# A change to a kernel

A Trainium2 kernel in Tile. Each change is traced through the code before it is run; then its result is given, and at the end why.

## The inputs

From the reference program:

~~~python
D_MODEL = 1024
BATCH = 1
SEQ = 512
DEPTH = 2
POOL_GROUPS = 4
POOL_GROUP_DIM = D_MODEL // 16
POOL_WIDTH = POOL_GROUPS * POOL_GROUP_DIM
POOL_WINDOWS = (2, 4, 8, 16)
MLA_HEADS = 8
MLA_NOPE_DIM = D_MODEL // 16
MLA_ROPE_DIM = D_MODEL // 32
MLA_V_DIM = D_MODEL // 16
MLA_Q_RANK = 3 * D_MODEL // 8
MLA_KV_RANK = D_MODEL // 4
MLA_QK_DIM = MLA_NOPE_DIM + MLA_ROPE_DIM
MLA_WIDTH = MLA_HEADS * MLA_V_DIM
ROPE_THETA = 10000.0
Q_BLOCK = 128
LRU_WIDTH = D_MODEL // 4
LRU_HEADS = 4
LRU_HEAD_DIM = LRU_WIDTH // LRU_HEADS
CONV_WIDTH = 4
LRU_C = 8.0
N_BRANCH = 3
D_FF = 4 * D_MODEL
EPS = 1e-6
IN_POOL_END = POOL_WIDTH
IN_Q_END = IN_POOL_END + MLA_Q_RANK
IN_KV_END = IN_Q_END + MLA_KV_RANK + MLA_ROPE_DIM
IN_LRU_END = IN_KV_END + LRU_WIDTH
IN_COLS = IN_LRU_END + N_BRANCH * D_MODEL
HEAD_DIM = 128
BLOCK = 128
GRID_W = 64
NEG_INF = -1e30
RET_HEADS = D_MODEL // 256
RET_DK = 128
RET_DV = 256
RET_CHUNK = 128
RET_THETA = 10000.0
SWA_HEADS = D_MODEL // HEAD_DIM
def setup_inputs(seed=0):
    out = dict(first_inputs(seed))
    for name, value in second_inputs(seed + 1).items():
        if name != "x":
            out[name + "_2"] = value
    return out
def setup_inputs(seed=0):
    import zlib
    import numpy as np
    out = dict(_drawn_inputs(seed))
    spreads = {}
    factors = {'g_q': 8.0,
     'g_kv': 4.527,
     'b_lru_a': 8.0,
     'b_lru_x': 8.0,
     'b_gate': 8.0,
     'ret_norm_2': 2.884,
     'swa_q_norm_2': 8.0,
     'swa_k_norm_2': 8.0,
     'swa_sink_2': 8.0,
     'ax_q_norm_2': 8.0,
     'ax_k_norm_2': 8.0}
    for name, (base, spread) in spreads.items():
        noise = np.random.default_rng([zlib.crc32(name.encode()), seed]).standard_normal(out[name].shape)
        drawn = base * np.exp(spread * noise) if base else spread * noise
        out[name] = __import__('jax').numpy.asarray(drawn.astype(out[name].dtype))
    for name, factor in factors.items():
        out[name] = (out[name] * factor).astype(out[name].dtype)
    return out
~~~

## The kernel

This version passes the check below. Parts that the changes do not touch are left out, as marked.

~~~python
import contextlib
import math
import numpy as np
import concourse.bass as bass
import concourse.tile as tile
from concourse import mybir
F32 = mybir.dt.float32
F32R = mybir.dt.float32r
AF = mybir.ActivationFunctionType
ALU = mybir.AluOpType
AX = mybir.AxisListType
S = 512
D = 1024
P = 128
KD = D // P
FF = 4 * D
KF = FF // P
NB = S // P
EPS = 1e-6
NEG = -1e30
HM = 8
QK = 96
QR = 384
KVR = 256
ROPE = 32
POOL0, QL0, KV0, KR0, LRU0, GATE0 = 0, 256, 640, 896, 928, 1184
RH = 4
SWH = 8
GW = 64
AHEAD = 3
def _rng(a, n=P):
    return tuple(range(a, a + n))
def _gemm(name, l, cols, k0=0, nk=KD):
    return [(name, l, _rng((k0 + k) * P), tuple(cols)) for k in range(nk)]
def _pairs(cols):
    return tuple(tuple(cols[i:i + P]) for i in range(0, len(cols), P))
def slab_ckv(l, i):
    return _gemm("w_in", l, _rng(KV0 + P * i))
def slab_kr(l):
    kr = list(range(KR0, KR0 + 32))
    sw = kr[16:] + kr[:16]
    return _gemm("w_in", l, kr + sw + kr + sw)
def slab_in(l, c0):
    return _gemm("w_in", l, _rng(c0))
def q_cols(h):
    nope = list(range(h * QK, h * QK + 64))
    rp = list(range(h * QK + 64, h * QK + 96))
    sw = rp[16:] + rp[:16]
    return nope + rp + sw if h % 2 == 0 else rp + sw + nope
def slab_qup(l, n):
    out = []
    for t in range(8 * n, 8 * n + 8):
        h, k = divmod(t, 3)
        out.append(("w_q_up", l, _rng(k * P), tuple(q_cols(h))))
    return out
def slab_kn(l):
    out = []
    for j in range(HM // 2):
        cols = _rng(2 * j * P, 64) + _rng((2 * j + 1) * P, 64)
        for k in range(2):
            out.append(("w_kv_up", l, _rng(k * P), cols))
    return out
def slab_v(l):
    out = []
    for k in range(2):
        for j in range(4):
            cols = _rng(2 * j * P + 64, 64) + _rng((2 * j + 1) * P + 64, 64)
            out.append(("w_kv_up", l, _rng(k * P), cols))
    return out
def slab_diag(l):
    out = []
    for name in ("w_pool_grp", "w_lru_a", "w_lru_x"):
        for c in range(2):
            out.append((name, (l, 2 * c), "diag", None))
    return out + [None, None]
def slab_cat_a(l, n):
    out = []
    for d in (2 * n, 2 * n + 1):
        for k in range(2):
            out.append(("w_pool_proj", l, _rng(k * P), _rng(d * P)))
        for k in range(2):
            out.append(("w_lru_proj", l, _rng(k * P), _rng(d * P)))
    return out
def slab_cat_b(l, n):
    return [("w_mla_o", l, _rng(k * P), _rng(d * P)) for d in (2 * n, 2 * n + 1) for k in range(4)]
def slab_tok(name, l, c0, half):
    out = []
    for k in range(4 * half, 4 * half + 4):
        for j in range(2):
            out.append((name, l, _rng(k * P), _rng(c0 + j * P)))
    return out
def slab_out(name, l, k0, n):
    return [(name, l, _rng((k0 + k) * P), _rng(d * P)) for d in (2 * n, 2 * n + 1) for k in range(4)]
def ax_cols(c0):
    return [c0 + i for i in list(range(0, 32)) + list(range(64, 96)) + list(range(32, 64)) + list(range(96, 128))]
def ffn_plan(n1, n2, l):
    out = [_gemm(n1, l, _rng(f * P)) for f in range(9)]
    nf = 9
    for g in range(KF // 8):
        for d in range(KD):
            out.append(_gemm(n2, l, _rng(d * P), k0=8 * g))
            if nf < KF:
                out.append(_gemm(n1, l, _rng(nf * P)))
                nf += 1
    return out
R_Q, R_K, R_V, R_G, S_Q, S_K, S_V = 0, 512, 1024, 2048, 3072, 4096, 4352
# ... lines 107 to 151 left out
def vec_plan():
    at, n = {}, 0
    for name, w in (
        ("g_mix", 16), ("g_ffn", 16), ("g_q", 6), ("g_kv", 4), ("pool_scale", 4), ("conv_w", 16), ("conv_b", 4),
        ("b_lru_a", 4), ("b_lru_x", 4), ("b_gate", 48), ("g_final", 8), ("norm_mix_2", 16), ("norm_mlp_2", 16),
        ("ret_norm_2", 8), ("swa_q_norm_2", 1), ("swa_k_norm_2", 1), ("ax_q", 1), ("ax_k", 1),
        ("sink", 8), ("soft", 12),
    ):
        at[name] = n
        n += w
    return at, n
def const_tables():
    f = np.float32
    def angles(pos, dim, theta=10000.0):
        inv = f(theta) ** (-np.arange(0, dim, 2, dtype=f) / f(dim))
        return (pos.astype(f)[None, :] * inv.astype(f)[:, None]).astype(f)
# ... lines 168 to 170 left out
    rc, rs = np.concatenate([c, c]), np.concatenate([-s, s])
# ... lines 172 to 196 left out
    ret = np.concatenate([np.tile(np.cos(a), (2, 1)), np.concatenate([np.sin(a), -np.sin(a)])], axis=1)
    ar, ac = angles(pos // GW, 64), angles(pos % GW, 64)
    a = np.concatenate([ar, ac])
    ax = np.concatenate([np.tile(np.cos(a), (2, 1)), np.concatenate([np.sin(a), -np.sin(a)])], axis=1)
# ... lines 201 to 204 left out
def build(tc, a, upto=None):
    nc = tc.nc
    plan = slab_plan()
    V, NV = vec_plan()
    es = contextlib.ExitStack()
    def pool(name, bufs, stack=es, **kw):
        if kw.get("space") is None:
            kw["reuse_waits"] = "tile"
        return stack.enter_context(tc.tile_pool(name=name, bufs=bufs, **kw))
# ... lines 214 to 217 left out
    nrm = pool("nrm", 1)
    psp = pool("ps", 1, space=bass.MemoryType.PSUM)
    dram = pool("dr", 1, space=bass.MemoryType.DRAM)
    def ps(tag):
        t = psp.tile([P, S], F32, name="ps_" + tag, tag=tag, bufs={"acc": 4, "s": 2, "tr": 1, "o": 1}[tag])
        return t
    vec = cpool.tile([P, NV], F32, name="vec")
    nc.sync.dma_start(vec, a["vec"])
    def vc(name, i=0, n=1):
        return vec[:, V[name] + i:V[name] + i + n]
    slabs = {}
    pos = [0, 0]
    def fetch():
        i = pos[0]
        if i >= len(plan):
            return
        pos[0] += 1
        w = rawp.tile([P, 8, P], F32, name="w")
        nc.sync.dma_start(w, a["w"][i])
        h = hip.tile([P, 8, P], F32R, name="h")
        nc.scalar.activation(h, w, AF.Copy)
        lo = lop.tile([P, 8, P], F32R, name="lo")
        nc.vector.tensor_sub(lo, w, h.bitcast(F32))
        slabs[i] = (h, lo)
    def slab(want):
        i = pos[1]
        assert plan[i] == want, (i, plan[i][0], want[0])
        pos[1] += 1
        while pos[0] < min(len(plan), i + 1 + AHEAD):
            fetch()
        return slabs.pop(i)
    def mm3(out, w, x, first, last):
        nc.tensor.matmul(out, w[0], x[0], start=first, stop=False)
        nc.tensor.matmul(out, w[0], x[1], start=False, stop=False)
        nc.tensor.matmul(out, w[1], x[0], start=False, stop=last)
    def mul(out, x, y, eng=None):
        (eng or nc.vector).tensor_mul(out, x, y)
    def add(out, x, y, eng=None):
        (eng or nc.vector).tensor_add(out, x, y)
    def stt(out, x, s, y, op0=ALU.mult, op1=ALU.mult):
        nc.vector.scalar_tensor_tensor(out, x, s, y, op0=op0, op1=op1)
    def split(hi, lo, src, scale=None):
        if scale is None:
            nc.scalar.activation(hi, src, AF.Copy)
            nc.vector.tensor_sub(lo, src, hi.bitcast(F32))
        else:
            nc.scalar.activation(hi, src, AF.Copy, scale=scale)
            stt(lo, src, scale, hi.bitcast(F32), op1=ALU.subtract)
    onesf = cpool.tile([P, P], F32, name="onesf")
    nc.vector.memset(onesf, 1.0)
    ones = cpool.tile([P, P], F32R, name="ones")
    nc.vector.tensor_copy(ones, onesf)
    ident = cpool.tile([P, P], F32, name="ident")
    nc.sync.dma_start(ident, a["cst"][:, 3 * S:3 * S + P])
    xh = cpool.tile([P, KD, S], F32R, name="xh")
    xl = cpool.tile([P, KD, S], F32R, name="xl")
    def gemm(w, acc=None, k0=0, nk=KD, x=None):
        acc = acc if acc is not None else ps("acc")
        for k in range(nk):
            xx = (xh[:, k], xl[:, k]) if x is None else x(k)
            mm3(acc, (w[0][:, k0 + k], w[1][:, k0 + k]), xx, k == 0, k == nk - 1)
        return acc
    class Sum:
        def __init__(self, tag="ssq"):
            self.s = nrm.tile([P, S], F32, name=tag)
            self.n = 0
        def add(self, src, scale=None):
            dst = self.s if self.n == 0 else nrm.tile([P, S], F32, name="sq")
            if scale is None:
                nc.scalar.activation(dst, src, AF.Square)
            else:
                nc.scalar.activation(dst, src, AF.Square, scale=scale)
            if self.n:
                add(self.s, self.s, dst, nc.gpsimd)
            self.n += 1
        def spread(self):
            sp = nrm.tile([P, 2, S], F32R, name="ssp", bufs=1)
            split(sp[:, 0], sp[:, 1], self.s)
            t = ps("acc")
            nc.tensor.matmul(t, ones, sp[:, 0], start=True, stop=False)
            nc.tensor.matmul(t, ones, sp[:, 1], start=False, stop=True)
            return t
        def r2(self, n):
            t = self.spread()
            m = nrm.tile([P, S], F32, name="m")
            nc.vector.tensor_scalar(m, t, 1.0 / n, EPS, op0=ALU.mult, op1=ALU.add)
            r = nrm.tile([P, S], F32, name="r2b", bufs=2)
            nc.vector.reciprocal(r, m)
            return m, r
    def rsqrt(y, m, r, t):
        nc.scalar.activation(y, r, AF.Sqrt)
        nc.scalar.activation(t, y, AF.Square)
        stt(t, t, -0.5, m)
        stt(y, t, 1.5, y, op0=ALU.add)
        return y
    def root(mr, name="rb"):
        y = nrm.tile([P, S], F32, name=name)
        return rsqrt(y, mr[0], mr[1], nrm.tile([P, S], F32, name="sq"))
    def split_x(d, src, g):
        split(xh[:, d], xl[:, d], src, g)
    soft = cpool.tile([P, 12], F32, name="soft")
    soft4 = cpool.tile([P, 8], F32, name="soft4")
    with tc.tile_pool(name="sf", bufs=1) as sf:
        v = vc("soft", 0, 12)
        T = {n: sf.tile([P, 12], F32, name="sf_" + n) for n in ("ab", "e", "t", "w", "w2", "p")}
        stt(T["ab"], v, -1.0, v, op1=ALU.max)
        nc.scalar.activation(T["e"], T["ab"], AF.Exp, scale=-1.0)
        nc.vector.tensor_scalar_add(T["t"], T["e"], 2.0)
        nc.vector.reciprocal(T["t"], T["t"])
        mul(T["w"], T["e"], T["t"])
        mul(T["w2"], T["w"], T["w"])
        nc.vector.memset(T["p"], 1.0 / 21.0)
        mul(T["p"], T["p"], T["w2"])
        for k in range(9, 0, -1):
            stt(T["p"], T["p"], 1.0 / (2 * k + 1), T["w2"], op0=ALU.add)
        stt(T["p"], T["p"], 1.0, T["w"], op0=ALU.add)
        nc.vector.tensor_scalar(T["t"], v, -1.0, 0.0, op0=ALU.mult, op1=ALU.max)
        stt(soft, T["p"], 2.0, T["t"], op1=ALU.add)
    nc.vector.tensor_scalar_mul(soft4[:, 0:4], soft[:, 0:4], -8.0)
    nc.vector.tensor_scalar_mul(soft4[:, 4:8], soft[:, 0:4], 8.0)
    def ffn(n1, n2, l, xs, r2b, after):
        with contextlib.ExitStack() as st:
            yp = pool("y", 18, st)
            tp = pool("ft", 2, st)
            ys = {}
            def ff1(f):
                acc = gemm(slab(_gemm(n1, l, _rng(f * P))))
                t = tp.tile([P, S], F32, name="t")
                nc.scalar.activation(t, acc, AF.Relu)
                yf = tp.tile([P, S], F32, name="yf")
                mul(yf, t, t)
                y = yp.tile([P, 2, S], F32R, name="y")
                nc.scalar.activation(y[:, 0], t, AF.Square)
                nc.vector.tensor_sub(y[:, 1], yf, y[:, 0].bitcast(F32))
                ys[f] = y
            def ff2(g, d):
                w = slab(_gemm(n2, l, _rng(d * P), k0=8 * g))
                acc = gemm(w, x=lambda k: (ys[8 * g + k][:, 0], ys[8 * g + k][:, 1]))
                t = tp.tile([P, S], F32, name="t2")
                mul(t, acc, r2b)
                add(xs[d], xs[d], t, None if g == KF // 8 - 1 else nc.gpsimd)
            for f in range(9):
                ff1(f)
            nf = 9
            for g in range(KF // 8):
                for d in range(KD):
                    ff2(g, d)
                    if nf < KF:
                        ff1(nf)
                        nf += 1
                    if g == KF // 8 - 1:
                        after(d)
    xd = dram.tile([P, KD, S], F32, name="xd")
    md = dram.tile([P, KD, S], F32, name="md")
    def mixer1(l, rb, xsrc, xs, mkpool):
        outer, late = contextlib.ExitStack(), contextlib.ExitStack()
        latp = pool("lat", 1, late)
        ckv, qlat, vt = [], [], []
        tabq = []
        for nm in ("tabqe", "tabqo"):
            tabq.append(latp.tile([P, S], F32, name=nm))
        maskt = latp.tile([P, S], F32, name="maskt")
        nc.sync.dma_start(maskt, a["cst"][:, 2 * S:3 * S])
        kp = latp.tile([P, 2, 2, S], F32R, name="kp")
        xx = lambda t: (lambda k: (t[k][:, 0], t[k][:, 1]))
        with contextlib.ExitStack() as st:
            ap = pool("pa", 1, st)
            cnt = ap.tile([P, 2, 17], F32, name="cnt")
            nc.sync.dma_start(cnt, a["cst"][:, 3 * S + 2 * P:].rearrange("p (c s) -> p c s", c=2))
            sel = ap.tile([P, P], F32, name="sel")
            nc.sync.dma_start(sel, a["cst"][:, 3 * S + P:3 * S + 2 * P])
            for j in range(2):
                nc.sync.dma_start(tabq[j], a["cst"][:, j * S:(j + 1) * S])
            def t(name="t", bufs=6):
                return ap.tile([P, S], F32, name=name, tag="t", bufs=8)
            def pair(name, bufs):
                return ap.tile([P, 2, S], F32R, name=name, bufs=bufs)
            PAD = 16
            us = []
            for i in range(4):
                u = ap.tile([P, PAD + S], F32, name="u", bufs=4)
                nc.gpsimd.memset(u[:, 0:PAD], 0.0)
                acc = gemm(slab(slab_in(l, (LRU0, LRU0 + P, POOL0, POOL0 + P)[i])))
                mul(u[:, PAD:], acc, rb)
                us.append(u)
            wd = slab(slab_diag(l))
            lru, poolo = [], []
            cs, rs, iis = [], [], []
            for c in range(2):
                u = us[c]
                wv = lambda j: vc("conv_w", l * 8 + c * 4 + j)
                f = t("cv")
                nc.vector.tensor_scalar(f, u[:, PAD:], wv(3), vc("conv_b", 2 * l + c), op0=ALU.mult, op1=ALU.add)
                for j in range(3):
                    stt(f, u[:, PAD - 3 + j:PAD - 3 + j + S], wv(j), f, op1=ALU.add)
                cp = pair("cp", 2)
                split(cp[:, 0], cp[:, 1], f)
                cs.append((f, cp))
            for c in range(2):
                f, cp = cs[c]
                for j, (lst, nm) in enumerate(((rs, "b_lru_a"), (iis, "b_lru_x"))):
                    acc = ps("acc")
                    jj = 2 + 2 * j + c
                    mm3(acc, (wd[0][:, jj], wd[1][:, jj]), (cp[:, 0], cp[:, 1]), True, True)
                    g = t("ri")
                    nc.scalar.activation(g, acc, AF.Sigmoid, bias=vc(nm, 2 * l + c))
                    lst.append(g)
            for c in range(2):
                f, r, ii = cs[c][0], rs[c], iis[c]
                i4 = 2 * l + c
                th, av, w1 = t("th"), t("av"), t("w1")
                nc.scalar.activation(th, r, AF.Tanh, scale=soft4[:, 4 + i4:5 + i4])
                nc.scalar.activation(av, r, AF.Exp, scale=soft4[:, i4:i4 + 1])
                mul(w1, av, av)
                stt(th, w1, 1.0, th, op0=ALU.add)
                nc.scalar.activation(th, th, AF.Sqrt)
                mul(ii, ii, f)
                mul(ii, ii, th)
                nc.vector.tensor_tensor_scan(f, av, ii, 0.0, op0=ALU.mult, op1=ALU.add)
                lp = pair("lp", 2)
                split(lp[:, 0], lp[:, 1], f)
                lru.append(lp)
            for c in range(2):
                u = us[2 + c]
                cur, sh = u, 1
                res = {}
                n_lv = 2 if c == 0 else 4
                for lv in range(n_lv):
                    nx = ap.tile([P, PAD + S], F32, name="sh", bufs=3)
                    nc.gpsimd.memset(nx[:, 0:PAD], 0.0)
                    lo_p = 64 if lv == n_lv - 1 else 0
                    add(nx[lo_p:, PAD:], cur[lo_p:, PAD:], cur[lo_p:, PAD - sh:PAD - sh + S])
                    if lv == n_lv - 2:
                        low = nx
# ... lines 452 to 459 left out
                acc = ps("acc")
# ... lines 461 to 464 left out
            def latent(keys, gname, n, out, deferred):
                zs, sq = [], Sum()
                for i, k in enumerate(keys):
                    acc = gemm(slab(k))
                    z = ap.tile([P, S], F32, name="z", bufs=4)
                    mul(z, acc, rb)
                    zs.append(z)
                    sq.add(z)
                return zs, sq
            zs, sq = latent([slab_ckv(l, i) for i in range(2)], "g_kv", 2, ckv, False)
            rkv = root(sq.r2(KVR), "rk")
            for i in range(2):
                f = t("cn")
                stt(f, zs[i], vc("g_kv", 2 * l + i), rkv)
                pr = latp.tile([P, 2, S], F32R, name="ckv", bufs=2)
# ... lines 480 to 486 left out
            acc = ps("acc")
# ... lines 488 to 492 left out
            for i in range(3):
                pr = latp.tile([P, 2, S], F32R, name="qlat", bufs=3)
# ... lines 495 to 514 left out
        oT = [otp.tile([P, 2, S], F32R, name="oT", bufs=4) for _ in range(HM // 2)]
        zg = []
        with contextlib.ExitStack() as st:
# ... lines 518 to 520 left out
            for b in range(NB):
                acc = ps("acc")
# ... lines 523 to 529 left out
                pr = bp.tile([P, 2, S], F32R, name="vt", bufs=4)
# ... lines 531 to 534 left out
            for h in range(HM):
# ... lines 536 to 542 left out
                    acc = ps("acc")
# ... lines 544 to 547 left out
                acc = ps("acc")
                for k in range(3):
                    mm3(acc, qw[3 * h + k], xx(qlat)(k), k == 0, k == 2)
                f = bp.tile([P, S], F32, name="qf", bufs=1)
                mul(f, acc, tabq[e])
                q = bp.tile([P, 2, S], F32R, name="q", bufs=2)
                split(q[:, 0], q[:, 1], f)
                mx = bp.tile([P, NB], F32, name="mx", bufs=3)
                sm = bp.tile([P, NB], F32, name="sm", bufs=3)
                pt = []
                for b in range(NB):
# ... lines 559 to 565 left out
                    p = bp.tile([P, S], F32, name="p", bufs=5)
# ... lines 567 to 576 left out
                for kb in range(NB):
                    tr = ps("tr")
                    for b in range(kb, NB):
                        nc.tensor.transpose(tr[:, b * P:(b + 1) * P], pt[b][:, kb * P:(kb + 1) * P], ident)
                    pr = bp.tile([P, 2, S], F32R, name="pt", bufs=3)
# ... lines 582 to 594 left out
                z = xsp.tile([P, S], F32, name="zg", bufs=8)
# ... lines 596 to 598 left out
        with contextlib.ExitStack() as st:
            cp_ = pool("pc", 1, st)
            mg = []
            for d in range(KD):
                if d % 2 == 0:
                    wc = slab(slab_cat_b(l, d // 2))
                m0 = cp_.tile([P, S], F32, name="m0", bufs=3)
# ... lines 606 to 608 left out
                f = cp_.tile([P, S], F32, name="mf", bufs=3)
                mul(f, zg[d], yacc)
                add(f, f, m0)
                pr = cp_.tile([P, 2, S], F32R, name="mg", bufs=8)
                split(pr[:, 0], pr[:, 1], f)
                mg.append(pr)
            sq = Sum()
            for d in range(KD):
                xt = cp_.tile([P, S], F32, name="xt", bufs=3)
                nc.sync.dma_start(xt, xsrc[:, d])
                acc = gemm(slab(_gemm("w_out", l, _rng(d * P))), x=xx(mg))
                xs.append(xsp.tile([P, S], F32, name="zg", bufs=8))
                add(xs[d], acc, xt)
                split_x(d, xs[d], vc("g_ffn", 8 * l + d))
                sq.add(xs[d])
        outer.close()
        return sq.r2(D)
    def outproj(name, k0, ps_, xs, after=None):
        for n in range(4):
            w = slab(slab_out(name, 0, k0, n))
            for i in range(2):
                d = 2 * n + i
                acc = gemm(w, k0=4 * i, nk=4, x=lambda k: (ps_[k][:, 0], ps_[k][:, 1]))
                add(xs[d], xs[d], acc)
                if after:
                    after(d)
    def token_cols(dst, rb):
        for b in range(NB):
            t = nrm.tile([P, P], F32, name="tk", bufs=1)
            nc.vector.tensor_tensor_reduce(out=t, in0=rb[:, b * P:(b + 1) * P], in1=ident, op0=ALU.mult,
                                           op1=ALU.add, scale=1.0, scalar=0.0, accum_out=dst[:, b:b + 1])
    def values(sp, name, c0, rt, mk):
        w0, w1 = slab(slab_tok(name, 0, c0, 0)), slab(slab_tok(name, 0, c0, 1))
        out = []
        for b in range(NB):
            acc = ps("acc")[:, 0:256]
            for k in range(KD):
                w = (w0, w1)[k // 4]
                kk = 2 * (k % 4)
                wk = [w[i][:, kk:kk + 2].rearrange("p a b -> p (a b)") for i in range(2)]
                x0, x1 = xh[:, k, b * P:(b + 1) * P], xl[:, k, b * P:(b + 1) * P]
                nc.tensor.matmul(acc, x0, wk[0], start=k == 0, stop=False)
                nc.tensor.matmul(acc, x0, wk[1], start=False, stop=False)
                nc.tensor.matmul(acc, x1, wk[0], start=False, stop=k == KD - 1)
            v = mk()
            split(v[:, 0], v[:, 1], acc, rt[:, b:b + 1])
            out.append(v)
        return out
    def rope(mp, acc, tabs, out=None):
        t1 = mp.tile([P, S], F32, name="rp1", tag="rp", bufs=4)
        t2 = mp.tile([P, S], F32, name="rp2", tag="rp", bufs=4)
        mul(t1, acc, tabs[0])
        mul(t2[0:64], acc[64:P], tabs[1][64:P])
        mul(t2[64:P], acc[0:64], tabs[1][0:64])
        add(t1, t1, t2, nc.gpsimd)
        return t1
    def kscale(mp, acc, rb, r2b):
        sq = Sum()
        sq.add(acc)
        t = sq.spread()
        m = mp.tile([P, S], F32, name="ksc", bufs=1)
        stt(m, t, 1.0 / P, r2b)
        nc.vector.tensor_scalar_add(m, m, EPS)
        r, y, t = (mp.tile([P, S], F32, name="p", bufs=5) for _ in range(3))
        nc.vector.reciprocal(r, m)
        rsqrt(y, m, r, t)
        mul(m, y, rb)
        return m
    def qstats(mp, st_ps, i, acc):
        f = mp.tile([P, S], F32, name="qsf", bufs=1)
        nc.scalar.activation(f, acc, AF.Square)
        sp = mp.tile([P, 2, S], F32R, name="qsp", bufs=1)
        split(sp[:, 0], sp[:, 1], f)
        for b in range(NB):
            o = st_ps[:, 8 * i + 2 * b:8 * i + 2 * b + 2]
            nc.tensor.matmul(o, sp[:, 0, b * P:(b + 1) * P], ones[:, 0:2], start=True, stop=False)
            nc.tensor.matmul(o, sp[:, 1, b * P:(b + 1) * P], ones[:, 0:2], start=False, stop=True)
    def qscale(mp, st_ps, rt, r2t):
        qs = mp.tile([P, 4, NB], F32, name="qs", bufs=2)
        nc.vector.tensor_copy(qs, st_ps[:, 0:32].rearrange("p (h b t) -> p h b t", h=4, t=2)[:, :, :, 0])
        for i in range(4):
            stt(qs[:, i], qs[:, i], 1.0 / P, r2t)
        nc.vector.tensor_scalar_add(qs, qs, EPS)
        r, y, t = (mp.tile([P, 4, NB], F32, name=n) for n in ("qr", "qy", "qt"))
        nc.vector.reciprocal(r, qs)
        rsqrt(y, qs, r, t)
        for i in range(4):
            stt(qs[:, i], y[:, i], P ** -0.5, rt)
        return qs
    def attend(mp, q, k, v, vcol, qs, bias, sink, oT, near):
        mx = mp.tile([P, NB], F32, name="mx", bufs=3)
        sm = mp.tile([P, NB], F32, name="sm", bufs=3)
        lohi = [(max(0, b - 1) * P, min(NB, b + 2) * P) if near else (0, S) for b in range(NB)]
        pt = []
        for b in range(NB):
# ... lines 704 to 710 left out
            p = mp.tile([P, S], F32, name="p", bufs=5)
            c = slice(b, b + 1)
            if near:
# ... lines 714 to 718 left out
                es = mp.tile([P, 1], F32, name="es", bufs=4)
# ... lines 720 to 730 left out
        for i, kb in enumerate(order):
            b0, b1 = (max(0, kb - 1), min(NB, kb + 2)) if near else (0, NB)
            tr = ps("tr")
            for b in range(b0, b1):
                c = kb * P - lohi[b][0]
                nc.tensor.transpose(tr[:, b * P:(b + 1) * P], pt[b][:, c:c + P], ident)
            pr = mp.tile([P, 2, S], F32R, name="pt", bufs=3)
            c0, c1 = b0 * P, b1 * P
            split(pr[:, 0, c0:c1], pr[:, 1, c0:c1], tr[:, c0:c1])
            f1 = c1
            if i == 0 and c1 < S:
# ... lines 742 to 746 left out
            nc.tensor.matmul(o[:, c0:c1], v0, pr[:, 1, c0:c1], start=False, stop=False)
            nc.tensor.matmul(o[:, c0:c1], v1, pr[:, 0, c0:c1], start=False, stop=i == NB - 1)
        split(oT[:, 0], oT[:, 1], o)
    def even(rb, r2b, xs, finish):
        e = "w_in_even_2"
        outer = contextlib.ExitStack()
        op = pool("eo", 1, outer)
        rt = op.tile([P, 2 * NB], F32, name="rt")
        token_cols(rt[:, 0:NB], rb)
        token_cols(rt[:, NB:], r2b)
        sw = []
        with contextlib.ExitStack() as st:
            mp = pool("sw", 1, st)
            ks = []
            for i in range(2):
                acc = gemm(slab(_gemm(e, 0, _rng(S_K + P * i))))
                m = kscale(mp, acc, rb, r2b)
                f = mp.tile([P, S], F32, name="kf", bufs=1)
                stt(f, acc, vc("swa_k_norm_2"), m)
                k = mp.tile([P, 2, S], F32R, name="k", bufs=2)
                split(k[:, 0], k[:, 1], f)
                ks.append(k)
            vs = values(mp, e, S_V, rt, lambda: mp.tile([P, 2, 256], F32R, name="v", bufs=4))
            for g in range(2):
                qq = []
                st_ps = ps("tr")
                for i in range(4):
                    acc = gemm(slab(_gemm(e, 0, _rng(S_Q + P * (4 * g + i)))))
                    q = mp.tile([P, 2, S], F32R, name="q", bufs=5)
                    split(q[:, 0], q[:, 1], acc, vc("swa_q_norm_2"))
                    qstats(mp, st_ps, i, acc)
                    qq.append(q)
                qs = qscale(mp, st_ps, rt[:, 0:NB], rt[:, NB:])
                for i in range(4):
                    h = 4 * g + i
                    bias = mp.tile([P, 384], F32, name="bias", bufs=2)
                    nc.sync.dma_start(bias, bias_view(h))
                    oT = mp.tile([P, 2, S], F32R, name="soT", bufs=6)
                    attend(mp, qq[i], ks[g], vs, P * g, qs[:, i], bias, vc("sink", h), oT, True)
                    sw.append(oT)
                    if h == 5:
                        outproj("w_out_even_2", 8, sw[0:4], xs)
            outproj("w_out_even_2", 12, sw[4:8], xs)
        with contextlib.ExitStack() as st:
            mp = pool("rt", 1, st)
            tab = mp.tile([P, 2, S], F32, name="tab")
            nc.sync.dma_start(tab, a["rope_ret"].rearrange("p (c s) -> p c s", c=2))
            for i in range(2):
                mul(tab[:, i], tab[:, i], rb)
            ys = []
            for h in range(RH):
                qk = []
                for c0 in (R_Q, R_K):
                    acc = gemm(slab(_gemm(e, 0, _rng(c0 + P * h))))
                    f = rope(mp, acc, (tab[:, 0], tab[:, 1]))
                    t = mp.tile([P, 2, S], F32R, name="rqk", bufs=3)
                    split(t[:, 0], t[:, 1], f)
                    qk.append(t)
                vs = values(mp, e, R_V + 256 * h, rt, lambda: mp.tile([P, 2, 256], F32R, name="rv", bufs=5))
                gs = []
                for i in range(2):
                    acc = gemm(slab(_gemm(e, 0, _rng(R_G + 256 * h + P * i))))
                    f = mp.tile([P, S], F32, name="gs", bufs=2)
# ... lines 810 to 812 left out
                dt = mp.tile([P, 896], F32, name="dt", bufs=1)
# ... lines 814 to 816 left out
                for jb in range(NB):
# ... lines 818 to 820 left out
                    f = mp.tile([P, S], F32, name="sf", bufs=2)
                    c = 384 - P * jb
                    stt(f, s, P ** -0.5, dt[:, c:c + S])
                    pr = mp.tile([P, 2, S], F32R, name="rs", bufs=2)
# ... lines 825 to 830 left out
                for i in range(2):
                    f = mp.tile([P, S], F32, name="of", bufs=2)
                    nc.scalar.activation(f, os_[i], AF.Copy)
                    sq.add(f)
                    of.append(f)
                rr = root(sq.r2(256), "rk")
                for i in range(2):
                    stt(of[i], of[i], vc("ret_norm_2", 2 * h + i), rr)
                    mul(of[i], of[i], gs[i])
                    y = mp.tile([P, 2, S], F32R, name="ry", bufs=5)
                    split(y[:, 0], y[:, 1], of[i])
                    ys.append(y)
                if h % 2:
                    outproj("w_out_even_2", 2 * (h - 1), ys[2 * (h - 1):2 * (h + 1)], xs, finish if h == 3 else None)
        outer.close()
    def odd(rb, r2b, xs, finish):
        o = "w_in_odd_2"
        with contextlib.ExitStack() as st:
            mp = pool("ax", 1, st)
            rt = mp.tile([P, 2 * NB], F32, name="rt")
            token_cols(rt[:, 0:NB], rb)
            token_cols(rt[:, NB:], r2b)
            tab = mp.tile([P, 2, S], F32, name="tab")
            nc.sync.dma_start(tab, a["rope_ax"].rearrange("p (c s) -> p c s", c=2))
            tk = [mp.tile([P, S], F32, name="p", bufs=5) for _ in range(2)]
            for i in range(2):
                nc.vector.tensor_scalar_mul(tk[i], tab[:, i], vc("ax_k"))
            for i in range(2):
                nc.vector.tensor_scalar_mul(tab[:, i], tab[:, i], vc("ax_q"))
            ks = []
            for i in range(2):
                acc = gemm(slab(_gemm(o, 0, ax_cols(D + P * i))))
                f = rope(mp, acc, tk)
                m = kscale(mp, acc, rb, r2b)
                mul(f, f, m)
                k = mp.tile([P, 2, S], F32R, name="k", bufs=2)
                split(k[:, 0], k[:, 1], f)
                ks.append(k)
            vs = values(mp, o, D + 256, rt, lambda: mp.tile([P, 2, 256], F32R, name="v", bufs=4))
            oTs = []
            for g in range(2):
                qq = []
                st_ps = ps("tr")
                for i in range(4):
                    acc = gemm(slab(_gemm(o, 0, ax_cols(P * (4 * g + i)))))
                    f = rope(mp, acc, (tab[:, 0], tab[:, 1]))
                    q = mp.tile([P, 2, S], F32R, name="q", bufs=5)
                    split(q[:, 0], q[:, 1], f)
                    qstats(mp, st_ps, i, acc)
                    qq.append(q)
                qs = qscale(mp, st_ps, rt[:, 0:NB], rt[:, NB:])
                if g == 1:
                    outproj("w_out_odd_2", 0, oTs[0:4], xs)
                for i in range(4):
                    oT = mp.tile([P, 2, S], F32R, name="aoT", bufs=5)
                    attend(mp, qq[i], ks[g], vs, P * g, qs[:, i], None, None, oT, False)
                    oTs.append(oT)
            outproj("w_out_odd_2", 4, oTs[4:8], xs, finish)
    dd = dram.tile([RH, P, 896], F32, name="dd")
    bd = dram.tile([SWH, P * 511], F32, name="bd")
    def bias_view(h):
        return bd[h, 127:127 + 510 * P].rearrange("(p c) -> p c", c=510)[:, 0:384]
    def tables():
        with contextlib.ExitStack() as st:
            tp = pool("tb", 1, st)
            df = tp.tile([P, 896], F32, name="df")
            nc.sync.dma_start(df, a["diff"])
            oh = tp.tile([33, 511], F32, name="oh")
            nc.sync.dma_start(oh, a["onehot"])
            t5 = tp.tile([33, SWH], F32, name="t5")
            nc.sync.dma_start(t5, a["t5"])
            for h in range(RH):
                f, g = tp.tile([P, 896], F32, name="df1", bufs=2), tp.tile([P, 896], F32, name="df2", bufs=2)
                nc.vector.tensor_scalar(f, df, 0.0, soft[:, 4 + h:5 + h], op0=ALU.max, op1=ALU.mult)
                nc.vector.tensor_scalar(g, df, 0.0, soft[:, 8 + h:9 + h], op0=ALU.min, op1=ALU.mult)
                nc.vector.tensor_sub(f, g, f)
                nc.scalar.activation(f, f, AF.Exp)
                nc.sync.dma_start(dd[h], f)
            for h in range(SWH):
                lt = tp.tile([33, P], F32, name="lt", bufs=2)
                nc.vector.tensor_scalar_mul(lt, onesf[0:33], t5[:, h:h + 1])
                acc = ps("tr")
                nc.tensor.matmul(acc[:, 0:511], lt, oh, start=True, stop=True)
                f = tp.tile([P, 511], F32, name="bt", bufs=2)
                nc.scalar.activation(f, acc[:, 0:511], AF.Copy)
                nc.sync.dma_start(bd[h].rearrange("(p c) -> p c", c=511), f)
    out = a["out"]
    def dump(xs):
        for d in range(KD):
            nc.sync.dma_start(out[:, d], xs[d])
    sq = Sum()
    with tc.tile_pool(name="x0", bufs=4) as x0:
        for d in range(KD):
            xt = x0.tile([P, S], F32, name="x0t")
            nc.sync.dma_start(xt, a["xT"][:, d])
            split_x(d, xt, vc("g_mix", d))
            sq.add(xt)
    mr = sq.r2(D)
    xsrc = a["xT"]
    for l in range(2):
        rb = root(mr)
        stx = contextlib.ExitStack()
        xs = []
        _, r2b = mixer1(l, rb, xsrc, xs, lambda: pool("xs%d" % l, 1, es if l == 1 else stx, side="right"))
        if l == 0:
            tables()
        if upto == ("mix", l):
            dump(xs)
            stx.close()
            es.close()
            return
        sq = Sum()
        if l == 0:
            def after(d):
                nc.sync.dma_start(xd[:, d], xs[d])
                split_x(d, xs[d], vc("g_mix", 8 + d))
                sq.add(xs[d])
            ffn("w_ff1", "w_ff2", l, xs, r2b, after)
            stx.close()
            xsrc = xd
            mr = sq.r2(D)
        else:
            gg = cpool.tile([P, KD], F32, name="gg")
            mul(gg, vc("g_final", 0, 8), vc("norm_mix_2", 0, 8))
            sg = Sum("rk")
            def after(d):
                split_x(d, xs[d], gg[:, d:d + 1])
                sq.add(xs[d])
                sg.add(xs[d], vc("g_final", d))
            ffn("w_ff1", "w_ff2", l, xs, r2b, after)
        if upto == ("ffn", l):
            dump(xs)
            es.close()
            return
    mr = sq.r2(D)
    r1b = root(mr, "ssq")
    t = sg.spread()
    m = nrm.tile([P, S], F32, name="m")
    stt(m, t, 1.0 / D, mr[1])
    nc.vector.tensor_scalar_add(m, m, EPS)
    r2b = nrm.tile([P, S], F32, name="r2b", bufs=2)
    nc.vector.reciprocal(r2b, m)
    rb = root((m, r2b))
    mul(r2b, r2b, mr[1])
    mul(rb, rb, r1b)
    for d in range(KD):
        stt(xs[d], xs[d], vc("g_final", d), r1b)
    if upto == "block1":
        dump(xs)
        es.close()
        return
    for l in range(2):
        sq = Sum()
        def finish(d):
            split_x(d, xs[d], vc("norm_mlp_2", 8 * l + d))
            sq.add(xs[d])
        (even if l == 0 else odd)(rb, r2b, xs, finish)
        _, r2f = sq.r2(D)
        if upto == ("mix2", l):
            dump(xs)
            es.close()
            return
        if l == 0:
            sq2 = Sum()
            def after(d):
                split_x(d, xs[d], vc("norm_mix_2", 8 + d))
                sq2.add(xs[d])
        else:
            def after(d):
                nc.sync.dma_start(out[:, d], xs[d])
        ffn("w_mlp_up_2", "w_mlp_down_2", l, xs, r2f, after)
        if upto == ("ffn2", l):
            dump(xs)
            es.close()
            return
        if l == 0:
            mr = sq2.r2(D)
            rb, r2b = root(mr), mr[1]
    assert pos[1] == len(plan)
    es.close()
def _chunks(v):
    return v.reshape(-1, P).T
def device_inputs(inp):
# ... lines 1014 to 1017 left out
    for i, sl in enumerate(plan):
        for j, b in enumerate(sl):
            if b is None:
                continue
            name, l, rows, cols = b
# ... lines 1023 to 1033 left out
    V, NV = vec_plan()
    vec = np.zeros((P, NV), np.float32)
    def put(name, val):
        vec[:, V[name]:V[name] + val.shape[1]] = val
# ... lines 1038 to 1052 left out
def kernel(**inputs):
# ... lines 1054 to 1057 left out
    args = {n: nc.dram_tensor(n, v.shape, mybir.dt.from_np(v.dtype), kind="ExternalInput").ap()
            for n, v in arrays.items()}
    args["out"] = nc.dram_tensor("out", (P, KD, S), F32, kind="ExternalOutput").ap()
# ... lines 1061 to 1066 left out
~~~

## The check

Each version is built for the chip and then run in the instruction-level simulator with its race detector on. The run must end, and the outputs must be finite and agree with the reference within bounds. A version can fail by a data race, a semaphore race, a deadlock, NaN or inf, wrong values, a read of memory that it has not written, or a refusal by the build. The simulator fills memory that was never written with NaN and refuses most reads of bytes that still belong to an earlier tile. Tile gives a tile its slot at its first write; tiles of one tag take their slots in the order in which the code first writes them, while other ready work may be reordered; a deadlock over slots is found when the kernel is built.

## Change 1, to the kernel above

~~~diff
--- before.py
+++ after.py
@@ -277,6 +277,13 @@
             xx = (xh[:, k], xl[:, k]) if x is None else x(k)
             mm3(acc, (w[0][:, k0 + k], w[1][:, k0 + k]), xx, k == 0, k == nk - 1)
         return acc
+    def gemm2(w0, w1):
+        accs = [ps("acc"), ps("acc")]
+        for ks in (range(KD - 1), (KD - 1,)):
+            for acc, w in zip(accs, (w0, w1)):
+                for k in ks:
+                    mm3(acc, (w[0][:, k], w[1][:, k]), (xh[:, k], xl[:, k]), k == 0, k == KD - 1)
+        return accs
     class Sum:
         def __init__(self, tag="ssq"):
             self.s = nrm.tile([P, S], F32, name=tag)
@@ -335,13 +342,14 @@
         stt(soft, T["p"], 2.0, T["t"], op1=ALU.add)
     nc.vector.tensor_scalar_mul(soft4[:, 0:4], soft[:, 0:4], -8.0)
     nc.vector.tensor_scalar_mul(soft4[:, 4:8], soft[:, 0:4], 8.0)
-    def ffn(n1, n2, l, xs, r2b, after):
+    def ffn(n1, n2, l, xs, sq, after):
         with contextlib.ExitStack() as st:
             yp = pool("y", 18, st)
             tp = pool("ft", 2, st)
             ys = {}
-            def ff1(f):
-                acc = gemm(slab(_gemm(n1, l, _rng(f * P))))
+            def ff1(f, acc=None):
+                if acc is None:
+                    acc = gemm(slab(_gemm(n1, l, _rng(f * P))))
                 t = tp.tile([P, S], F32, name="t")
                 nc.scalar.activation(t, acc, AF.Relu)
                 yf = tp.tile([P, S], F32, name="yf")
@@ -356,8 +364,12 @@
                 t = tp.tile([P, S], F32, name="t2")
                 mul(t, acc, r2b)
                 add(xs[d], xs[d], t, None if g == KF // 8 - 1 else nc.gpsimd)
+            w0 = slab(_gemm(n1, l, _rng(0)))
+            accs = gemm2(w0, slab(_gemm(n1, l, _rng(P))))
             for f in range(9):
-                ff1(f)
+                ff1(f, accs[f] if f < 2 else None)
+                if f == 2:
+                    _, r2b = sq.r2(D)
             nf = 9
             for g in range(KF // 8):
                 for d in range(KD):
@@ -369,7 +381,7 @@
                         after(d)
     xd = dram.tile([P, KD, S], F32, name="xd")
     md = dram.tile([P, KD, S], F32, name="md")
-    def mixer1(l, rb, xsrc, xs, mkpool):
+    def mixer1(l, getr, xsrc, xs, mkpool):
         outer, late = contextlib.ExitStack(), contextlib.ExitStack()
         latp = pool("lat", 1, late)
         ckv, qlat, vt = [], [], []
@@ -389,16 +401,23 @@
             for j in range(2):
                 nc.sync.dma_start(tabq[j], a["cst"][:, j * S:(j + 1) * S])
             def t(name="t", bufs=6):
-                return ap.tile([P, S], F32, name=name, tag="t", bufs=8)
+                return ap.tile([P, S], F32, name=name, tag="t", bufs=10)
             def pair(name, bufs):
                 return ap.tile([P, 2, S], F32R, name=name, bufs=bufs)
             PAD = 16
             us = []
+            w0 = slab(slab_in(l, LRU0))
+            accs = gemm2(w0, slab(slab_in(l, LRU0 + P)))
             for i in range(4):
                 u = ap.tile([P, PAD + S], F32, name="u", bufs=4)
                 nc.gpsimd.memset(u[:, 0:PAD], 0.0)
-                acc = gemm(slab(slab_in(l, (LRU0, LRU0 + P, POOL0, POOL0 + P)[i])))
-                mul(u[:, PAD:], acc, rb)
+                acc = accs[i] if i < 2 else gemm(slab(slab_in(l, POOL0 + P * (i - 2))))
+                if i == 2:
+                    rb = getr()
+                    for j in range(2):
+                        mul(us[j][:, PAD:], accs[j], rb)
+                if i >= 2:
+                    mul(u[:, PAD:], acc, rb)
                 us.append(u)
             wd = slab(slab_diag(l))
             lru, poolo = [], []
@@ -422,18 +441,23 @@
                     g = t("ri")
                     nc.scalar.activation(g, acc, AF.Sigmoid, bias=vc(nm, 2 * l + c))
                     lst.append(g)
+            ths, avs = [], []
             for c in range(2):
-                f, r, ii = cs[c][0], rs[c], iis[c]
-                i4 = 2 * l + c
-                th, av, w1 = t("th"), t("av"), t("w1")
-                nc.scalar.activation(th, r, AF.Tanh, scale=soft4[:, 4 + i4:5 + i4])
-                nc.scalar.activation(av, r, AF.Exp, scale=soft4[:, i4:i4 + 1])
-                mul(w1, av, av)
-                stt(th, w1, 1.0, th, op0=ALU.add)
-                nc.scalar.activation(th, th, AF.Sqrt)
-                mul(ii, ii, f)
-                mul(ii, ii, th)
-                nc.vector.tensor_tensor_scan(f, av, ii, 0.0, op0=ALU.mult, op1=ALU.add)
+                th = t("th")
+                nc.scalar.activation(th, rs[c], AF.Tanh, scale=soft4[:, 4 + 2 * l + c:5 + 2 * l + c])
+                ths.append(th)
+            for c in range(2):
+                av = t("av")
+                nc.scalar.activation(av, rs[c], AF.Exp, scale=soft4[:, 2 * l + c:2 * l + c + 1])
+                avs.append(av)
+                mul(rs[c], av, av)
+                stt(ths[c], rs[c], 1.0, ths[c], op0=ALU.add)
+                mul(iis[c], iis[c], cs[c][0])
+            for c in range(2):
+                nc.scalar.activation(ths[c], ths[c], AF.Sqrt)
+                mul(iis[c], iis[c], ths[c])
+                f = cs[c][0]
+                nc.vector.tensor_tensor_scan(f, avs[c], iis[c], 0.0, op0=ALU.mult, op1=ALU.add)
                 lp = pair("lp", 2)
                 split(lp[:, 0], lp[:, 1], f)
                 lru.append(lp)
@@ -622,7 +646,7 @@
                 split_x(d, xs[d], vc("g_ffn", 8 * l + d))
                 sq.add(xs[d])
         outer.close()
-        return sq.r2(D)
+        return sq
     def outproj(name, k0, ps_, xs, after=None):
         for n in range(4):
             w = slab(slab_out(name, 0, k0, n))
@@ -674,18 +698,18 @@
         rsqrt(y, m, r, t)
         mul(m, y, rb)
         return m
-    def qstats(mp, st_ps, i, acc):
+    def qstats(mp, qs, i, acc):
+        st_ps = ps("s")
         f = mp.tile([P, S], F32, name="qsf", bufs=1)
         nc.scalar.activation(f, acc, AF.Square)
         sp = mp.tile([P, 2, S], F32R, name="qsp", bufs=1)
         split(sp[:, 0], sp[:, 1], f)
         for b in range(NB):
-            o = st_ps[:, 8 * i + 2 * b:8 * i + 2 * b + 2]
+            o = st_ps[:, 2 * b:2 * b + 2]
             nc.tensor.matmul(o, sp[:, 0, b * P:(b + 1) * P], ones[:, 0:2], start=True, stop=False)
             nc.tensor.matmul(o, sp[:, 1, b * P:(b + 1) * P], ones[:, 0:2], start=False, stop=True)
-    def qscale(mp, st_ps, rt, r2t):
-        qs = mp.tile([P, 4, NB], F32, name="qs", bufs=2)
-        nc.vector.tensor_copy(qs, st_ps[:, 0:32].rearrange("p (h b t) -> p h b t", h=4, t=2)[:, :, :, 0])
+        nc.vector.tensor_copy(qs[:, i], st_ps[:, 0:2 * NB].rearrange("p (b t) -> p b t", t=2)[:, :, 0])
+    def qscale(mp, qs, rt, r2t):
         for i in range(4):
             stt(qs[:, i], qs[:, i], 1.0 / P, r2t)
         nc.vector.tensor_scalar_add(qs, qs, EPS)
@@ -747,10 +771,13 @@
             nc.tensor.matmul(o[:, c0:c1], v0, pr[:, 1, c0:c1], start=False, stop=False)
             nc.tensor.matmul(o[:, c0:c1], v1, pr[:, 0, c0:c1], start=False, stop=i == NB - 1)
         split(oT[:, 0], oT[:, 1], o)
-    def even(rb, r2b, xs, finish):
+    def even(getr, xs, finish):
         e = "w_in_even_2"
         outer = contextlib.ExitStack()
         op = pool("eo", 1, outer)
+        w0 = slab(_gemm(e, 0, _rng(S_K)))
+        accs = gemm2(w0, slab(_gemm(e, 0, _rng(S_K + P))))
+        rb, r2b = getr()
         rt = op.tile([P, 2 * NB], F32, name="rt")
         token_cols(rt[:, 0:NB], rb)
         token_cols(rt[:, NB:], r2b)
@@ -759,7 +786,7 @@
             mp = pool("sw", 1, st)
             ks = []
             for i in range(2):
-                acc = gemm(slab(_gemm(e, 0, _rng(S_K + P * i))))
+                acc = accs[i]
                 m = kscale(mp, acc, rb, r2b)
                 f = mp.tile([P, S], F32, name="kf", bufs=1)
                 stt(f, acc, vc("swa_k_norm_2"), m)
@@ -769,14 +796,14 @@
             vs = values(mp, e, S_V, rt, lambda: mp.tile([P, 2, 256], F32R, name="v", bufs=4))
             for g in range(2):
                 qq = []
-                st_ps = ps("tr")
+                qs = mp.tile([P, 4, NB], F32, name="qs", bufs=2)
                 for i in range(4):
                     acc = gemm(slab(_gemm(e, 0, _rng(S_Q + P * (4 * g + i)))))
                     q = mp.tile([P, 2, S], F32R, name="q", bufs=5)
                     split(q[:, 0], q[:, 1], acc, vc("swa_q_norm_2"))
-                    qstats(mp, st_ps, i, acc)
+                    qstats(mp, qs, i, acc)
                     qq.append(q)
-                qs = qscale(mp, st_ps, rt[:, 0:NB], rt[:, NB:])
+                qs = qscale(mp, qs, rt[:, 0:NB], rt[:, NB:])
                 for i in range(4):
                     h = 4 * g + i
                     bias = mp.tile([P, 384], F32, name="bias", bufs=2)
@@ -843,8 +870,11 @@
                 if h % 2:
                     outproj("w_out_even_2", 2 * (h - 1), ys[2 * (h - 1):2 * (h + 1)], xs, finish if h == 3 else None)
         outer.close()
-    def odd(rb, r2b, xs, finish):
+    def odd(getr, xs, finish):
         o = "w_in_odd_2"
+        w0 = slab(_gemm(o, 0, ax_cols(D)))
+        accs = gemm2(w0, slab(_gemm(o, 0, ax_cols(D + P))))
+        rb, r2b = getr()
         with contextlib.ExitStack() as st:
             mp = pool("ax", 1, st)
             rt = mp.tile([P, 2 * NB], F32, name="rt")
@@ -859,7 +889,7 @@
                 nc.vector.tensor_scalar_mul(tab[:, i], tab[:, i], vc("ax_q"))
             ks = []
             for i in range(2):
-                acc = gemm(slab(_gemm(o, 0, ax_cols(D + P * i))))
+                acc = accs[i]
                 f = rope(mp, acc, tk)
                 m = kscale(mp, acc, rb, r2b)
                 mul(f, f, m)
@@ -870,15 +900,15 @@
             oTs = []
             for g in range(2):
                 qq = []
-                st_ps = ps("tr")
+                qs = mp.tile([P, 4, NB], F32, name="qs", bufs=2)
                 for i in range(4):
                     acc = gemm(slab(_gemm(o, 0, ax_cols(P * (4 * g + i)))))
                     f = rope(mp, acc, (tab[:, 0], tab[:, 1]))
                     q = mp.tile([P, 2, S], F32R, name="q", bufs=5)
                     split(q[:, 0], q[:, 1], f)
-                    qstats(mp, st_ps, i, acc)
+                    qstats(mp, qs, i, acc)
                     qq.append(q)
-                qs = qscale(mp, st_ps, rt[:, 0:NB], rt[:, NB:])
+                qs = qscale(mp, qs, rt[:, 0:NB], rt[:, NB:])
                 if g == 1:
                     outproj("w_out_odd_2", 0, oTs[0:4], xs)
                 for i in range(4):
@@ -925,13 +955,12 @@
             nc.sync.dma_start(xt, a["xT"][:, d])
             split_x(d, xt, vc("g_mix", d))
             sq.add(xt)
-    mr = sq.r2(D)
     xsrc = a["xT"]
+    getr = lambda sq=sq: root(sq.r2(D))
     for l in range(2):
-        rb = root(mr)
         stx = contextlib.ExitStack()
         xs = []
-        _, r2b = mixer1(l, rb, xsrc, xs, lambda: pool("xs%d" % l, 1, es if l == 1 else stx, side="right"))
+        sqf = mixer1(l, getr, xsrc, xs, lambda: pool("xs%d" % l, 1, es if l == 1 else stx, side="right"))
         if l == 0:
             tables()
         if upto == ("mix", l):
@@ -945,10 +974,10 @@
                 nc.sync.dma_start(xd[:, d], xs[d])
                 split_x(d, xs[d], vc("g_mix", 8 + d))
                 sq.add(xs[d])
-            ffn("w_ff1", "w_ff2", l, xs, r2b, after)
+            ffn("w_ff1", "w_ff2", l, xs, sqf, after)
             stx.close()
             xsrc = xd
-            mr = sq.r2(D)
+            getr = lambda sq=sq: root(sq.r2(D))
         else:
             gg = cpool.tile([P, KD], F32, name="gg")
             mul(gg, vc("g_final", 0, 8), vc("norm_mix_2", 0, 8))
@@ -957,35 +986,32 @@
                 split_x(d, xs[d], gg[:, d:d + 1])
                 sq.add(xs[d])
                 sg.add(xs[d], vc("g_final", d))
-            ffn("w_ff1", "w_ff2", l, xs, r2b, after)
+            ffn("w_ff1", "w_ff2", l, xs, sqf, after)
         if upto == ("ffn", l):
             dump(xs)
             es.close()
             return
-    mr = sq.r2(D)
-    r1b = root(mr, "ssq")
-    t = sg.spread()
-    m = nrm.tile([P, S], F32, name="m")
-    stt(m, t, 1.0 / D, mr[1])
-    nc.vector.tensor_scalar_add(m, m, EPS)
-    r2b = nrm.tile([P, S], F32, name="r2b", bufs=2)
-    nc.vector.reciprocal(r2b, m)
-    rb = root((m, r2b))
-    mul(r2b, r2b, mr[1])
-    mul(rb, rb, r1b)
-    for d in range(KD):
-        stt(xs[d], xs[d], vc("g_final", d), r1b)
-    if upto == "block1":
-        dump(xs)
-        es.close()
-        return
+    def getr2(sq=sq):
+        mr = sq.r2(D)
+        r1b = root(mr, "ssq")
+        t = sg.spread()
+        m = nrm.tile([P, S], F32, name="m")
+        stt(m, t, 1.0 / D, mr[1])
+        nc.vector.tensor_scalar_add(m, m, EPS)
+        r2b = nrm.tile([P, S], F32, name="r2b", bufs=2)
+        nc.vector.reciprocal(r2b, m)
+        rb = root((m, r2b))
+        mul(r2b, r2b, mr[1])
+        mul(rb, rb, r1b)
+        for d in range(KD):
+            stt(xs[d], xs[d], vc("g_final", d), r1b)
+        return rb, r2b
     for l in range(2):
         sq = Sum()
         def finish(d):
             split_x(d, xs[d], vc("norm_mlp_2", 8 * l + d))
             sq.add(xs[d])
-        (even if l == 0 else odd)(rb, r2b, xs, finish)
-        _, r2f = sq.r2(D)
+        (even if l == 0 else odd)(getr2, xs, finish)
         if upto == ("mix2", l):
             dump(xs)
             es.close()
@@ -998,14 +1024,15 @@
         else:
             def after(d):
                 nc.sync.dma_start(out[:, d], xs[d])
-        ffn("w_mlp_up_2", "w_mlp_down_2", l, xs, r2f, after)
+        ffn("w_mlp_up_2", "w_mlp_down_2", l, xs, sq, after)
         if upto == ("ffn2", l):
             dump(xs)
             es.close()
             return
         if l == 0:
-            mr = sq2.r2(D)
-            rb, r2b = root(mr), mr[1]
+            def getr2(sq2=sq2):
+                mr = sq2.r2(D)
+                return root(mr), mr[1]
     assert pos[1] == len(plan)
     es.close()
 def _chunks(v):
~~~

### Trace

1. The diff in order.
 - `gemm2` added: two `acc` banks, two slabs, k split 0..6 then 7.
 - `ffn` takes a `Sum`, runs f=0,1 from `gemm2`, and calls `sq.r2(D)` at f==2.
 - `mixer1` takes `getr`. Tag `t` goes from 8 to 10 slots, `rb` comes at i==2, and it returns `sq`.
 - LRU gate loop: split in three, `w1` dropped, `rs[c]` overwritten.
 - `qstats`/`qscale`: a PSUM `s` tile per head replaces one shared `tr` tile, with a copy into `qs[:, i]`.
 - `even`/`odd`: `gemm2` for the K columns before `getr()`.
 - Driver: `getr`, `getr2` closures replace eager norms; the block1 dump goes.

2. `gemm2` values. For acc 0, k=0 gives `start` true and k=0..6 leave `stop` false. Then acc 1 runs k=0..6, then acc 0 takes k=7 with `stop`, then acc 1 does. Could opening group 1 damage group 0? The two `ps("acc")` tiles are [128,512] F32, 2 KiB, one bank each. The Trainium skill's PSUM page says that `first_mm` clears bits only over the bank it writes. Each acc therefore sums 8×3 products as before. Indices `w[0][:, k]` reach 7 of 8.

3. Slab order. `slab` asserts `plan[i] == want`. The mixer asks LRU0, LRU0+128, POOL0, then POOL0+128 (i=2,3 give P*0, P*1): the old tuple. ffn asks `_rng(0)`, `_rng(128)`, then f=2..8. `even` asks S_K, S_K+128 first, and `odd` D, D+128 first. Nothing lies between these and their old places, so the sequence matches.

4. Two slabs held: could the prefetch deadlock? With w0 at index i, `slab` at i+1 fetches through i+4. A fetch short of a slot waits for matmuls on i. Those need slabs i, i+1 and xh, all produced earlier, none by the waiting fetch. `values` holds two slabs before its matmuls likewise. The `hip` and `lop` depths are left out; even at four slots the wait points backwards only.

5. PSUM `acc`, 4 slots, in the mixer. accs[0], accs[1], POOL0's acc and the spread tile make four. The spread tile waits for nobody. `mul(us[j][:, PAD:], accs[j], rb)` then frees two, and i=3 takes a fifth. In ffn, accs 0 and 1 are drained by `ff1(0)` and `ff1(1)`; acc 2 and the spread follow.

6. `acc` in `even`: accs 0 and 1, `sq.spread`, `sg.spread`, then `kscale`'s spread is the fifth while accs[0] waits for `m`. Would the fifth require accs[0]'s slot in rotation? That would be a cycle. The passing LRU loop answers: with 8 slots, cv×2, ri×4, th, av fill them, and ninth `w1` could not take cv0's slot, since `mul(ii, ii, f)` still reads it and the scan writes it; it takes r0's, free after Tanh and Exp. Slots therefore come from whichever is free. In `even` the bank of `sq.spread` is free once `m` is computed. No cycle.

7. Tag `t` with 10 slots: cv 2, ri 4, th 2, av 2 are exactly ten first writes, so the loop never waits within itself. `mul(rs[c], av, av)` follows both reads of `rs[c]`, Tanh in the first loop and Exp just before. Then ths = (av²+1)·tanh, sqrt, ii·f·sqrt and the scan into f: the old formula, with product order (ii·f)·th kept. `soft4` offsets are 4+2l+c and 2l+c, as before.

8. Space: two extra 2 KiB tiles add 4 KiB per partition in `pa`. The weight and constant pools and other lines are left out, so the total cannot be formed; this remains an unresolved risk. PSUM tags still total 4+2+1+1 = 8 banks.

9. `u` tiles at i=0,1: the memset fills columns 0..15, and columns 16..527 are written at i==2. Who reads them first? The conv `tensor_scalar(f, u[:, PAD:], ...)` after `wd`, later in code order. All four `u` fit 4 slots.

10. Which `Sum` does each deferred call read?
 - `getr` binds `sq=sq` from the x0 loop, later from ffn layer 0.
 - ffn receives `sqf`, not the new `sq = Sum()`.
 - `getr2(sq=sq)` binds block 1's last sum; the second binds `sq2`.

 The first `getr2` matters because `sq` is rebound in the second loop, and the default argument closes that.

11. The single `ssq` slot. Could a later sum overwrite a deferred one? mixer: `getr` runs before `latent`'s `Sum` writes. `sqf.s` is written at the mixer's end, no nrm tile is touched by `tables`, and it is read at f==2, before `after` writes its sum in g=3. In `even`, `getr2` reads `sq.s`, writes `r1b` into `ssq`, and finishes with `r1b` before `kscale` writes one. `finish`'s `Sum()` object exists earlier but is first written later. For `odd`, `sq2.s` is read before `kscale`.

12. Tag `rk`: `sg` is written in ffn layer 1 and read by `sg.spread()` in `getr2`. The next `rk` writer is the retention root, later. Tag `r2b`, two slots: ffn's A is read until its last ff2, `getr2` makes B and C, where C may take A's slot after that mul. B ends at `mul(r2b, r2b, mr[1])` and C at the second `kscale` of `even`, leaving room for the retention heads' tiles and then for the ffn's D. In `odd`, E has C's or D's slot.

13. `rb`, `r2b` as Python names. `latent` reads mixer's local `rb`, assigned at i==2. `ff2` is first called after the f loop, so ffn's `r2b` is bound. Hidden mixer lines come after that assignment apart from none in the printed stretch before it.

14. `xs[d]` is scaled by `g_final`·`r1b` now inside `getr2`, after `gemm2`. `gemm2` reads xh and xl, not xs; the scaling precedes `outproj`'s adds. xh is rewritten by `finish` only after the last input slabs. The residual values agree.

15. `qstats`: four groups per `s` bank write columns 0..7; each start is followed at once by its own accumulating matmul, so clearing the bank's bits loses nothing already complete. The TensorE page has matmuls completing in program order. The copy reads `[:, :, 0]`, columns 0,2,4,6, shape [128,4], into `qs[:, i]` [128,4]; Vector reading PSUM and writing SBUF is legal. All four `qs` rows are written before `qscale` reads `qs`. With two `s` slots, head 2 waits for head 0's copy, which waits for nothing later. `qs` has 2 slots for two groups.

16. Weighing: values, closures and slab order agree, and no slot cycle appears. The riskiest new access is `kscale`'s fifth `acc` while both K accumulators are held; the free bank left by `sq.spread`'s read into `m` closes it. What remains is the unseen SBUF total with 4 KiB added. The forecast is that the version should pass.

Verdict before the run: it passes the check (chance of passing: 86 in 100).

### Result

The version passed the check.

## Why change 1 passed

A near version deadlocked:

~~~text
DeadlockException: Deadlock detected!
Tile sh_467 (needed by I-468, InstMemset from kernel.py::471) is waiting for a slot of tag 'sh' (without tag= or offset=, a tile's tag is its name) of pool 'pa' (bufs=3); all of that tag's slots are held by sh_441, sh_444, sh_464.
Tile h_496 (needed by I-497, InstActivation from kernel.py::238) is waiting for a slot of tag 'h' (without tag= or offset=, a tile's tag is its name) of pool 'hi' (bufs=4); all of that tag's slots are held by h_225, h_287, h_339, h_371.
[cut]
~~~

From that version to this one:

~~~diff
--- before.py
+++ after.py
@@ -402,5 +402,5 @@
                 nc.sync.dma_start(tabq[j], a["cst"][:, j * S:(j + 1) * S])
             def t(name="t", bufs=6):
-                return ap.tile([P, S], F32, name=name, tag="t", bufs=8)
+                return ap.tile([P, S], F32, name=name, tag="t", bufs=10)
             def pair(name, bufs):
                 return ap.tile([P, 2, S], F32R, name=name, bufs=bufs)
~~~

The rule comes from the code: the rewritten LRU block needs nine tiles of tag `t` at once when it first writes `av`. `t("cv")` gives two, `t("ri")` four, and the first new loop adds two `th`. The next loop needs `av` while all eight remain wanted: `cs[c][0]` is read by `mul(iis[c], iis[c], cs[c][0])` and written by the scan, each `iis[c]` is read by later products, each `ths[c]` by `stt` and Sqrt. Each `rs[c]` has Exp still to come, which itself writes `av`.

With `bufs=8`, the first `av` therefore waits for a slot that only instructions behind that same `av` can free. `bufs=10` gives both `av` tiles free slots, so no wait arises inside the loops.

The old loop stood at 8 because it wrote `th` and `av` for one c only, and its ninth tile, `w1`, could take `r`'s slot once Exp had read it. The change dropped `w1` but made both `th` tiles precede any `av`.

The near version differs only in that number and deadlocked. Its printed lines name `sh_467` and `h_496`, with three and four holders. These are likely later work stuck behind the `t` cycle; the line for `t` is not among those printed before `[cut]`. Tile found the deadlock while building, so no program existed.

On a chip. No chip run of this version is shown, and a pass in the simulator leaves that open.

The trace in hindsight. The forecast was right. Step 7 decided it: "exactly ten first writes, so the loop never waits within itself" recounts correctly as 2+4+2+2. It did not test eight slots, so it never said that raising the number above eight was indispensable here, though step 6 had worked out why the old loop fitted in 8. Step 4 left the depth of `hip` open; the message gives `bufs=4` for tag `h`, the case it had considered. Step 8 left the SBUF total open because pool lines are left out; the build passing settles that the added 4 KiB fits. Step 13 leaned partly on left-out mixer lines.

To carry over. When a per-item loop is split into phases that share one slot tag, count the tiles live at the end of each phase, and check that the next phase's first write does not need a slot that only its own successors release.
